# A change to a kernel

A Trainium2 kernel in Tile for eight cores. Each change is traced through the code before it is run; then its result is given, and at the end why.

## The inputs

From the reference program:

~~~python
D_MODEL = 1024
BATCH = 1
SEQ = 2048
DEPTH = 2
GRID_W = 64
CTX_LEN = 256
N_MIXERS = 2
BLK = 128
WINDOW = 128
ROPE_BASE = 10000.0
EPS = 1e-6
NEG_INF = -1e30
A_HEADS = 16
A_KV_HEADS = 4
A_GROUP = A_HEADS // A_KV_HEADS
A_HEAD_DIM = 64
A_WIDTH = A_HEADS * A_HEAD_DIM
A_KV_WIDTH = A_KV_HEADS * A_HEAD_DIM
A_IN = A_WIDTH + 2 * A_KV_WIDTH + A_WIDTH
B_HEADS = 16
B_NOPE = 64
B_ROPE = 32
B_V = 64
B_Q_RANK = 256
B_KV_RANK = 128
B_WIDTH = B_HEADS * B_V
B_IN = B_Q_RANK + B_KV_RANK + B_ROPE + B_WIDTH
kernel_name = "hybrid_swa_sink_mla_dit_prefix"
_drawn_inputs = setup_float32
def setup_float32(seed: int = 0) -> dict:
    key = jax.random.key(0)
    ks = jax.random.split(key, 24)
    f = jnp.float32
    D = D_MODEL
    def w(k, shape, fan_in):
        return jax.random.normal(k, shape, f) * fan_in ** -0.5
    def gain(k, n):
        return 1.0 + 0.02 * jax.random.normal(k, (n,), f)
    return {
        "x": jax.random.normal(ks[0], (BATCH, SEQ, D), f),
        "c": jax.random.normal(ks[1], (BATCH, D), f),
        "ctx": jax.random.normal(ks[2], (BATCH, CTX_LEN, D), f),
        "c_ctx": jax.random.normal(ks[3], (D,), f),
        "norm_g_0": gain(ks[4], D),
        "ada_w_0": w(ks[5], (D, 3 * D), D),
        "ada_b_0": 0.02 * jax.random.normal(ks[6], (3 * D,), f),
        "a_w_in_0": w(ks[7], (D, A_IN), D),
        "a_sinks_0": 0.5 * jax.random.normal(ks[8], (A_HEADS,), f),
        "a_w_o_0": w(ks[9], (A_WIDTH, D), A_WIDTH),
        "norm_g_1": gain(ks[10], D),
        "ada_w_1": w(ks[11], (D, 3 * D), D),
        "ada_b_1": 0.02 * jax.random.normal(ks[12], (3 * D,), f),
        "b_w_in_1": w(ks[13], (D, B_IN), D),
        "b_q_norm_1": gain(ks[14], B_Q_RANK),
        "b_w_uq_1": w(ks[15], (B_Q_RANK, B_HEADS * (B_NOPE + B_ROPE)), B_Q_RANK),
        "b_kv_norm_1": gain(ks[16], B_KV_RANK),
        "b_w_ukv_1": w(ks[17], (B_KV_RANK, B_HEADS * (B_NOPE + B_V)), B_KV_RANK),
        "b_w_o_1": w(ks[18], (B_WIDTH, D), B_WIDTH),
        "final_g": gain(ks[19], D),
    }
def setup_float32(seed=0):
    import zlib
    import numpy as np
    out = dict(_drawn_inputs(seed))
    spreads = {}
    factors = {'norm_g_0': 8.0,
     'ada_b_0': 3.583,
     'a_sinks_0': 8.0,
     'norm_g_1': 8.0,
     'ada_b_1': 4.819,
     'b_q_norm_1': 8.0,
     'b_kv_norm_1': 8.0,
     'final_g': 2.824}
    for name, (base, spread) in spreads.items():
        noise = np.random.default_rng([zlib.crc32(name.encode()), seed]).standard_normal(out[name].shape)
        drawn = base * np.exp(spread * noise) if base else spread * noise
        out[name] = __import__('jax').numpy.asarray(drawn.astype(out[name].dtype))
    for name, factor in factors.items():
        out[name] = (out[name] * factor).astype(out[name].dtype)
    return out
def setup_inputs():
    return {k: jnp.asarray(v).astype(jnp.bfloat16) for k, v in setup_float32(0).items()}
~~~

## The kernel

This version passes the check below. Parts that the changes do not touch are left out, as marked.

~~~python
import numpy as np
import ml_dtypes
import concourse.bass as bass
import concourse.tile as tile
from concourse import mybir
F16 = mybir.dt.float16
BF = mybir.dt.bfloat16
F32 = mybir.dt.float32
ACTF = mybir.ActivationFunctionType
ALU = mybir.AluOpType
AX = mybir.AxisListType
GROUPS = [list(range(8))]
ALL = ("core_a", "core_b", "hbm")
EPS = 1e-6
def input_shard_spec():
    return {
        "x": (None, ALL, None),
        "ctx": (None, ALL, None),
        "ada_w_0": (None, ALL),
        "ada_w_1": (None, ALL),
        "ada_b_0": (ALL,),
        "ada_b_1": (ALL,),
        "b_w_uq_1": (None, ALL),
        "b_w_ukv_1": (None, ALL),
    }
def _angles(rot_dim):
    nf = rot_dim // 4
    inv = 10000.0 ** (-np.arange(nf, dtype=np.float64) / nf)
    t = np.arange(2048)
    ar = (t // 64)[:, None] * inv
    ac = (t % 64)[:, None] * inv
    return np.concatenate([ar, ar, ac, ac], axis=-1)
def _tables():
# ... lines 34 to 43 left out
    for p in range(8):
# ... lines 45 to 49 left out
        mask[p, :, 0, 128:256] = right
        mask[p, :, 0, 256:384] = none if p == 0 else left
        mask[p, :, 1, 0:128] = left
        mask[p, :, 1, 256:384] = none if p == 7 else right
        mask[p, :, 0, 384:512] = left.T
        mask[p, :, 0, 512:640] = right.T
        mask[p, :, 1, 384:512] = none if p == 0 else left.T
        mask[p, :, 1, 512:640] = none if p == 7 else right.T
    b = _angles(32)
    cb, sb = np.cos(b), np.sin(b)
# ... lines 60 to 68 left out
def kernel(tc, ins, outs):
    nc = tc.nc
    V, A, G, T, S = nc.vector, nc.scalar, nc.gpsimd, nc.tensor, nc.sync
# ... lines 72 to 75 left out
    PSUM = bass.MemoryType.PSUM
    with (
        tc.tile_pool(name="k", bufs=1) as kp,
        tc.tile_pool(name="w", bufs=2) as wp,
        tc.tile_pool(name="ps", bufs=1, space=PSUM) as pp,
        tc.tile_pool(name="dr", bufs=1, space=bass.MemoryType.DRAM) as dp,
    ):
        A.preload_act_table_set("natural_log_exp_and_others")
        BANKS = dict(bk=6, po=1, fl=1)
        def acc(dt=F32, n=512, tag="bk"):
            return pp.tile([128, n], dt, tag=tag, name=tag, bufs=BANKS[tag])
        def rows(src):
            return src.rearrange("(r c) -> r c", c=128)
        vec = kp.tile([16, 128], BF, name="vec")
        S.dma_start(out=vec[0:8, :], in_=rows(ins["c"][0, :]))
        A.dma_start(out=vec[8:16, :], in_=rows(ins["c_ctx"][:]))
        adaw = [None, None]
        adaw[0] = kp.tile([128, 8, 384], BF, tag="s60", name="adaw0")
        S.dma_start(out=adaw[0][:], in_=ins["ada_w_0"][:, :].rearrange("(k p) c -> p k c", p=128))
        xall = kp.tile([128, 2, 1024], BF, tag="xall", name="xall")
        xc = kp.tile([32, 1024], BF, tag="xc", name="xc")
        vec2 = [kp.tile([n, 128], BF, name=f"vec2{i}") for i, n in enumerate((11, 14))]
# ... lines 98 to 105 left out
        A.dma_start(out=xall[:], in_=ins["x"][0].rearrange("(t p) d -> p t d", p=128))
        A.dma_start(out=xc[:], in_=ins["ctx"][0])
        id32 = kp.tile([128, 128], F32, name="id32")
        G.memset(id32[:], 1.0)
        G.affine_select(out=id32[:], in_=id32[:], pattern=[[-1, 128]], compare_op=ALU.is_equal, fill=0.0, base=0, channel_multiplier=1)
        idbf = kp.tile([128, 128], BF, name="idbf")
        G.tensor_copy(idbf[:], id32[:])
        id16 = kp.tile([128, 128], F16, name="id16")
        G.tensor_copy(id16[:], id32[:])
        pair = kp.tile([128, 128], F32, name="pair")
        G.tensor_copy(pair[:, 0:64], id32[:, 0:64])
        G.tensor_tensor(out=pair[:, 0:64], in0=pair[:, 0:64], in1=id32[:, 64:128], op=ALU.add)
        G.tensor_copy(pair[:, 64:128], pair[:, 0:64])
        ehot = kp.tile([128, 128], F16, name="ehot")
# ... lines 120 to 122 left out
        epst = kp.tile([128, 1], F32, name="epst")
        V.memset(epst[:], EPS)
        ones = kp.tile([128, 128], BF, name="ones")
        V.memset(ones[:], 1.0)
        ss = kp.tile([128, 3], F32, name="ss")
        V.memset(ss[:], 1.0)
        rs = kp.tile([128, 3], F32, name="rs")
        vecT = kp.tile([128, 25], F32, name="vecT")
        def vec_part(i):
            c0, n = ((0, 11), (11, 14))[i]
            vps2 = acc(BF, 1024, "po")
            T.transpose(vps2[:, 0:n], vec2[i][:], idbf[0:n, 0:n])
            V.tensor_copy(vecT[:, c0:c0 + n], vps2[:, 0:n])
        ada = kp.tile([128, 2, 2, 24], F32, name="ada")
        modA = kp.tile([128, 2, 2, 8], F32, name="modA")
        am = [kp.tile([128, 3, 2], F32, name=f"am{l}") for l in range(2)]
        def ada_mm(l):
            ps_ = acc(tag="fl")
            for t in range(3):
                for k in range(8):
                    T.matmul(ps_[:, t * 4:t * 4 + 4], lhsT=adaw[l][:, k, t * 128:(t + 1) * 128],
                             rhs=scT[:, k].rearrange("p a b -> p (a b)"), start=k == 0, stop=k == 7)
            p4 = ps_[:, 0:12].rearrange("p (t a b) -> p t a b", a=2, b=2)
            V.tensor_tensor(out=am[l][:], in0=p4[:, :, 0, :],
                            in1=vecT[:, ro[f"ada_b_{l}"]:ro[f"ada_b_{l}"] + 3].unsqueeze(2).to_broadcast([128, 3, 2]), op=ALU.add)
            V.tensor_tensor(out=am[l][:], in0=p4[:, :, 1, :], in1=am[l][:], op=ALU.add)
        def ada_ex(l):
            aG = kp.tile([128, 8, 6], F32, name=f"aG{l}")
            with tc.collective(replica_groups=GROUPS, shared_outs=[aG[:]], sems=1) as cc:
                inc = cc.remote_dma_broadcast_einops(aG[:], am[l][:].rearrange("p a b -> p (a b)"), remote_sem=cc.sems[0],
                                                     repeat="R p f -> S p R f")
                cc.wait_inc(cc.sems[0], inc, acquire=[aG[:]])
            V.tensor_copy(ada[:, l].rearrange("p c (s t) -> p s t c", t=3), aG[:].rearrange("p s (t c) -> p s t c", t=3))
            gT = vecT[:, ro[f"norm_g_{l}"]:ro[f"norm_g_{l}"] + 8].unsqueeze(1).to_broadcast([128, 2, 8])
            V.scalar_tensor_tensor(modA[:, l], ada[:, l, :, 8:16], 1.0, gT, ALU.add, ALU.mult)
        with tc.manual_schedule(engines={mybir.EngineType.Activation, mybir.EngineType.DVE}):
            vps = acc(BF, 1024, "po")
            T.transpose(vps[:, 0:16], vec[:], idbf[0:16, 0:16])
            cT = kp.tile([128, 16], F32, name="cT")
            V.tensor_copy(cT[:], vps[:, 0:16])
            se = kp.tile([128, 16], F32, name="se")
            A.activation(se[:], cT[:], ACTF.Exp, scale=-1.0)
            V.tensor_scalar(se[:], se[:], 1.0, None, ALU.add)
            V.reciprocal(se[:], se[:])
            V.tensor_mul(se[:], se[:], cT[:])
            scT = kp.tile([128, 8, 2, 2], F16, name="scT")
# ... lines 169 to 174 left out
            wkv = kp.tile([128, 8, 512], BF, tag="s8", name="wkv")
            V.tensor_copy(wkv[:, 0:8, 0:1], am[0][:, 0, 0:1].unsqueeze(1).to_broadcast([128, 8, 1]))
            junk = wp.tile([128, 1024], BF, tag="junk", name="junk")
            A.activation(junk[:], xall[:, 0, :], ACTF.Square, scale=1.0 / 32, accum_out=ss[:, 0:1])
            junk = wp.tile([128, 1024], BF, tag="junk", name="junk")
            V.tensor_tensor_reduce(out=junk[:], in0=xall[:, 1, :], in1=xall[:, 1, :], scale=1.0 / 1024, scalar=0.0,
                                   op0=ALU.mult, op1=ALU.add, accum_out=ss[:, 1:2])
            junk = wp.tile([128, 1024], BF, tag="junk", name="junk")
            A.activation(junk[:32], xc[:], ACTF.Square, scale=1.0 / 32, accum_out=ss[:32, 2:3])
            A.activation(rs[:], ss[:], ACTF.Ln, bias=epst[:])
            A.activation(rs[:], rs[:], ACTF.Exp, scale=-0.5)
        ada_ex(0)
        win = ins["a_w_in_0"][:, :].rearrange("(k p) c -> p k c", p=128)
        for hf in range(4):
            S.dma_start(out=wkv[:, hf * 2:hf * 2 + 2, :], in_=win[:, hf * 2:hf * 2 + 2, 1024:1536])
        wq = wp.tile([128, 8, 1024], BF, tag="wbig", name="wq", bufs=3)
# ... lines 191 to 197 left out
        dg = [kp.tile([128, 2, 128], F16, name=f"dg{i}") for i in range(3)]
# ... lines 199 to 202 left out
        hi = kp.tile([128, 8, 288], F16, tag="hlat", name="hi")
        lo = kp.tile([128, 8, 288], F16, tag="lo", name="lo")
# ... lines 205 to 208 left out
        uc = kp.tile([128, 8, 32], F32, tag="rb", name="uc")
        V.tensor_tensor(out=uc[:], in0=pyc[:, 0:256].rearrange("p (k c) -> p k c", k=8),
                        in1=modA[:, 0, 1, :].unsqueeze(2).to_broadcast([128, 8, 32]), op=ALU.mult)
        G.tensor_tensor(out=uc[:], in0=uc[:], in1=ada[:, 0, 1, 0:8].unsqueeze(2).to_broadcast([128, 8, 32]), op=ALU.add)
        G.tensor_copy(hi[:, :, 256:288], uc[:])
        G.tensor_tensor(out=lo[:, :, 256:288], in0=uc[:], in1=hi[:, :, 256:288], op=ALU.subtract)
        for kk in range(4):
# ... lines 216 to 222 left out
            for d in range(2):
                k = 2 * kk + d
                u_ = wp.tile([128, 256], F32, tag="sile", name="u", bufs=3)
                y_ = py_[:, d * 256:d * 256 + 256]
                if d == 0:
                    V.tensor_scalar(u_[:], y_, modA[:, 0, 0, k:k + 1], ada[:, 0, 0, k:k + 1], ALU.mult, ALU.add)
                    A.copy(hi[:, k, 0:256], u_[:])
                    G.tensor_tensor(out=lo[:, k, 0:256], in0=u_[:], in1=hi[:, k, 0:256], op=ALU.subtract)
                else:
                    A.activation(u_[:], y_, ACTF.Identity, scale=modA[:, 0, 0, k:k + 1], bias=ada[:, 0, 0, k:k + 1])
                    V.tensor_copy(hi[:, k, 0:256], u_[:])
                    V.tensor_tensor(out=lo[:, k, 0:256], in0=u_[:], in1=hi[:, k, 0:256], op=ALU.subtract)
        taba = kp.tile([128, 2, 256], F32, name="taba")
        sinkr = kp.tile([128, 16], BF, name="sinkr")
        sinkq = kp.tile([128, 2, 2], BF, name="sinkq")
        mask1 = kp.tile([128, 2, 640], BF, tag="m1", name="mask1")
        wg = wp.tile([128, 8, 1024], BF, tag="wbig", name="wg", bufs=3)
# ... lines 240 to 253 left out
        sinkb = kp.tile([128, 2, 4, 2], F32, name="sinkb")
        G.tensor_copy(sinkb[:].rearrange("p a i g -> p a g i"), sinkr[:].rearrange("p (a g i) -> p a g i", a=2, g=2))
        sinkqf = kp.tile([128, 2, 2], F32, name="sinkqf")
        G.tensor_copy(sinkqf[:], sinkq[:])
        shuf = [(i + 16) % 32 for i in range(32)]
        H = [slice(0, 64), slice(64, 128)]
        vA = kp.tile([128, 6, 4, 65], F16, name="vA")
# ... lines 261 to 263 left out
        for k in range(8):
            for t in range(2):
                for hl_, src in enumerate((hi, lo)):
                    T.matmul(pk[t][:, 0:288], lhsT=wkv[:, k, t * 128:(t + 1) * 128], rhs=src[:, k, :],
                             start=k == 0 and hl_ == 0, stop=k == 7 and hl_ == 1)
        for k in range(8):
            for b in range(2):
                T.matmul(pv_[:, b * 256:b * 256 + 256], lhsT=hi[:, k, b * 128:(b + 1) * 128], rhs=wkv[:, k, 256:512],
                         start=k == 0 and b == 0, stop=k == 7 and b == 1, skip_group_check=True)
        for k in range(8):
            T.matmul(pvc[0:32, 0:256], lhsT=hi[:, k, 256:288], rhs=wkv[:, k, 256:512], start=k == 0, stop=k == 7)
        vc = kp.tile([32, 256], F16, name="vc")
        A.copy(vc[:], pvc[0:32, 0:256])
        def rope(dst_hi, dst_lo, s_, f_):
            t1 = wp.tile([128, 2, 256], F32, tag="t1", name="t1")
            t2 = wp.tile([128, 2, 256], F32, tag="t2", name="t2")
            V.stream_shuffle(t2[:], f_[:], shuf)
            G.tensor_tensor(out=t1[:], in0=f_[:], in1=taba[:, 0, :].unsqueeze(1).to_broadcast([128, 2, 256]), op=ALU.mult)
            V.tensor_tensor(out=t2[:], in0=t2[:], in1=taba[:, 1, :].unsqueeze(1).to_broadcast([128, 2, 256]), op=ALU.mult)
            V.tensor_tensor(out=s_[:, :, 0:256], in0=t1[:], in1=t2[:], op=ALU.add)
            A.copy(dst_hi, s_[:])
            V.tensor_tensor(out=dst_lo, in0=s_[:], in1=dst_hi, op=ALU.subtract)
        KN = kp.tile([128, 2, 2, 288], F16, name="KN")
        kf = wp.tile([128, 2, 256], F32, tag="kf", name="kf")
        ks = wp.tile([128, 2, 288], F32, tag="ksum", name="ksum")
        for t in range(2):
            A.copy(kf[:, t, :], pk[t][:, 0:256])
            A.copy(ks[:, t, 256:288], pk[t][:, 256:288])
        vown = kp.tile([128, 2, 256], F16, name="vown")
        rope(KN[:, :, 0, :], KN[:, :, 1, :], ks, kf)
        A.copy(vown[:], pv_[:].rearrange("p (b c) -> p b c", b=2))
        KC = kp.tile([128, 2, 2, 32], F16, name="KC")
        G.tensor_copy(KC[:], KN[:, :, :, 256:288])
        G.tensor_copy(vA[:, 2:4, :, 0:64], vown[:].rearrange("p b (h d) -> p b h d", d=64))
        KG = kp.tile([128, 8, 128], F16, tag="s2", name="KG")
        vcd = dp.tile([8, 32, 256], F16, name="vcd")
        kxd = dp.tile([8, 128, 1152], F16, name="kxd")
        vxd = dp.tile([8, 128, 512], F16, name="vxd")
# ... lines 302 to 309 left out
        KX = kp.tile([128, 4, 256], F16, name="KX")
# ... lines 311 to 314 left out
        KH = kp.tile([128, 4, 256], F16, tag="s2b", name="KH")
# ... lines 316 to 321 left out
        QN = kp.tile([128, 8, 2, 288], F16, tag="QN", name="QN")
        QC = kp.tile([128, 2, 2, 128], F16, name="QC")
        def heads(t):
            return [t // 4 * 8 + t % 4, t // 4 * 8 + 4 + t % 4]
        nzs = [kp.tile([128, 2, 128], F16, name=f"nz{i}") for i in range(2)]
# ... lines 327 to 329 left out
        def pass1c(t):
            mc_ = wp.tile([128, 2, 2], F32, tag="mxc", name="mxc", bufs=3)
            st_["mxc", t] = mc_
            st_["mx", t] = wp.tile([128, 2, 2], F32, tag="mx", name="mx", bufs=3)
            s1 = [acc(), acc()]
            for qb in range(2):
                for hf in range(2):
                    T.matmul(s1[hf][:, qb * 256:qb * 256 + 256], lhsT=QN[H[hf], t, 0, qb * 128:(qb + 1) * 128], rhs=KX[H[hf], t // 4 * 2, :],
                             start=qb == 0, stop=qb == 1, skip_group_check=True)
            for hf in range(2):
                V.reduce_max(out=mc_[:, hf, :], in_=s1[hf][:].rearrange("p (q c) -> p q c", q=2), axis=AX.X)
            V.tensor_tensor(out=mc_[:], in0=mc_[:], in1=sinkb[:, t // 4, t % 4, :].unsqueeze(2).to_broadcast([128, 2, 2]), op=ALU.max)
        def pass1(t, qb):
            mx = st_["mx", t]
            s1 = [acc(), acc()]
            for part in range(2):
                for hf in range(2):
                    q_ = QN[H[hf], t, 0, qb * 128:(qb + 1) * 128]
                    if part == 0:
                        T.matmul(s1[hf][:, 0:256], lhsT=q_, rhs=KN[H[hf], t // 4, 0, 0:256], start=True, stop=False, skip_group_check=True)
                    else:
                        T.matmul(s1[hf][:, 256:384], lhsT=q_, rhs=KH[H[hf], t // 4 * 2, qb * 128:qb * 128 + 128], start=False, stop=True,
                                 skip_group_check=True)
            for hf in range(2):
                junk = wp.tile([128, 640], BF, tag="junk", name="junk")
                V.tensor_tensor_reduce(out=junk[:, 0:384], in0=s1[hf][:, 0:384], in1=mask1[:, qb, 0:384], scale=1.0,
                                       scalar=st_["mxc", t][:, hf, qb:qb + 1], op0=ALU.add, op1=ALU.max,
                                       accum_out=mx[:, hf, qb:qb + 1])
        def fin1(t):
# ... lines 359 to 362 left out
            es = wp.tile([128, 2, 2], F32, tag="es", name="es", bufs=3)
            V.tensor_tensor(out=es[:], in0=nzv, in1=sinkb[:, t // 4, t % 4, :].unsqueeze(2).to_broadcast([128, 2, 2]), op=ALU.add)
            A.activation(es[:], es[:], ACTF.Exp)
            st_["es", t] = es
            pm = acc()
            for qb in range(2):
                T.matmul(pm[:, qb * 128:(qb + 1) * 128], lhsT=nz[:, qb, :], rhs=id16[:], start=True, stop=True)
            MN = wp.tile([128, 256], F16, tag="MN", name="MN")
            A.copy(MN[:], pm[:, 0:256])
            st_["MN", t] = MN
        for tp in range(4):
            qf = wp.tile([128, 2, 256], F32, tag="kf", name="qf")
            s_ = wp.tile([128, 2, 288], F32, tag="ksum", name="qsum")
            for d in range(2):
                pq = acc()
                hs = heads(2 * tp + d)
                for k in range(8):
                    for hl_, src in enumerate((hi, lo)):
                        for hf in range(2):
                            T.matmul(pq[H[hf], 0:288], lhsT=wq[:, k, hs[hf] * 64:hs[hf] * 64 + 64], rhs=src[:, k, :],
                                     start=k == 0 and hl_ == 0, stop=k == 7 and hl_ == 1)
                A.mul(qf[:, d, :], pq[:, 0:256], 0.125)
                A.mul(s_[:, d, 256:288], pq[:, 256:288], 0.125)
# ... lines 386 to 388 left out
        adaw[1] = kp.tile([128, 8, 384], BF, tag="s60", name="adaw1")
        V.tensor_copy(adaw[1][:, 0, 0:1], KH[:, 0, 0:1])
        S.dma_start(out=adaw[1][:], in_=ins["ada_w_1"][:, :].rearrange("(k p) c -> p k c", p=128))
        woa = wp.tile([128, 8, 1024], BF, tag="wbig", name="woa", bufs=3)
# ... lines 393 to 399 left out
        wlat = kp.tile([128, 8, 416], BF, name="wlat")
        V.tensor_copy(wlat[:, 0, 0:1], QN[:, 6, 0, 0:1])
        S.dma_start(out=wlat[:], in_=winb[:, :, 0:416])
        wgb = wp.tile([128, 8, 1024], BF, tag="wbig", name="wgb", bufs=3)
        for hf in range(2):
            S.dma_start(out=wgb[:, :, hf * 512:(hf + 1) * 512], in_=winb[:, :, 416 + hf * 512:928 + hf * 512])
        silT = kp.tile([128, 8, 288], F16, tag="silT", name="silT")
        def silu_tile(dst, src, shape):
            x_ = wp.tile([128] + shape, F32, tag="ksum", name="silx")
            e_ = wp.tile([128] + shape, F32, tag="sile", name="sile", bufs=3)
            V.tensor_scalar(x_[:], src, -43.0, None, ALU.max)
            A.activation(e_[:], x_[:], ACTF.Exp, scale=-1.0)
            A.activation(e_[:], e_[:], ACTF.Ln, bias=1.0)
            A.activation(e_[:], e_[:], ACTF.Exp, scale=-1.0)
            G.tensor_tensor(out=dst, in0=x_[:], in1=e_[:], op=ALU.mult)
        def gate_a(t):
            pg = acc(tag="fl")
            hs = heads(t)
            for k in range(8):
                for hf in range(2):
                    T.matmul(pg[H[hf], 0:288], lhsT=wg[:, k, hs[hf] * 64:hs[hf] * 64 + 64], rhs=hi[:, k, :], start=k == 0, stop=k == 7)
            silu_tile(silT[:, t, :], pg[:, 0:288], [288])
        tabk = kp.tile([128, 2, 2, 32], F16, name="tabk")
        tabq = kp.tile([128, 2048], F16, name="tabq")
        wuq = kp.tile([128, 2, 2, 128], BF, name="wuq")
        wukv = kp.tile([128, 2, 128], BF, name="wukv")
        fgb = kp.tile([128, 512], BF, name="fgb")
# ... lines 427 to 441 left out
        xT = kp.tile([128, 8, 288], BF, tag="s46", name="xT")
        def make_xT():
            for k0, nk in [(0, 3), (3, 3), (6, 2)]:
                pt = acc(BF, 1024)
                for i in range(3):
                    for d in range(nk):
                        n = ntok[i]
                        T.transpose(pt[:, d * 288 + colof[i]:d * 288 + colof[i] + n], srcs[i][:, (k0 + d) * 128:(k0 + d + 1) * 128], idbf[:n, :n])
                V.tensor_copy(xT[:, k0:k0 + nk, :], pt[:, 0:nk * 288].rearrange("p (d c) -> p d c", c=288))
        ogT = kp.tile([128, 8, 288], F16, tag="s45", name="ogT")
        parts = [[("d", 0, 0, 256), ("d", 128, 0, 256)], [("c", 0, 0, 256), ("c", 128, 0, 256)],
                 [("h", 0, 0, 128), ("h", 128, 128, 128)]]
        def ktile(kind, t, hf, hl_, k0):
            a = t // 4
            if kind == "d":
                return KN[H[hf], a, hl_, k0:k0 + 128]
            return (KX if kind == "c" else KH)[H[hf], a * 2 + hl_, k0:k0 + 128]
        def pass2(t, pi):
            MN = st_["MN", t]
            s2 = [acc(), acc()]
            c0 = 0
            for kind, k0, q0, w in parts[pi]:
                for st in range(4):
                    for hf in range(2):
# ... lines 466 to 468 left out
                        r_ = [QN[H[hf], t, 0, q0:q0 + w], QN[H[hf], t, 1, q0:q0 + w], QN[H[hf], t, 0, q0:q0 + w], MN[H[hf], q0:q0 + w]][st]
                        T.matmul(o_, lhsT=l_, rhs=r_, start=st == 0 and c0 == 0, stop=st == 3 and pi == 1, skip_group_check=True)
                c0 += w
            st_["s2", t, pi] = s2
        def exps(t, pi):
            s2 = st_["s2", t, pi]
            w_ = 256 if pi == 2 else 512
            if pi != 1:
                m0 = 128 if pi == 0 else 0
                for hf in range(2):
                    T.matmul(s2[hf][:, m0:m0 + 256], lhsT=idbf[:], rhs=mask1[:, pi // 2, 384:640],
                             start=False, stop=True, skip_group_check=True)
            pe = wp.tile([128, 2, 512], BF, tag="peB", name="pe", bufs=6)
            for hf in range(2):
                A.activation(pe[:, hf, 0:w_], s2[hf][:, 0:w_], ACTF.Exp)
            st_["pe", t, pi] = pe
        def pv_a(t):
# ... lines 486 to 488 left out
            for hf in range(2):
                for qb in range(2):
                    u = hf * 2 + qb
                    blocks = [(1, qb * 128, 4), (1, 256 + qb * 128, 5), (0, qb * 128, 2), (0, 256 + qb * 128, 3), (2, qb * 128, qb)]
                    for bi, (pi, c_, kb) in enumerate(blocks):
                        T.matmul(po[:, u * 65:(u + 1) * 65], lhsT=pes[pi][:, hf, c_:c_ + 128], rhs=vA[:, kb, t // 4 * 2 + hf, :],
                                 start=u == 0 and bi == 0, stop=u == 3 and bi == 4, skip_group_check=True)
            po4 = po[:, 0:260].rearrange("p (u d) -> p u d", d=65)
            den = wp.tile([128, 4], F32, tag="den", name="den")
# ... lines 498 to 500 left out
            on = wp.tile([128, 2, 2, 64], F16, tag="on", name="on")
# ... lines 502 to 504 left out
        def tr_a(t):
            on = st_["on", t]
            pt = acc(F16, 1024)
            for qb in range(2):
                T.transpose(pt[:, qb * 128:(qb + 1) * 128], on[:, qb].rearrange("p h d -> p (h d)"), id16[:])
            V.tensor_tensor(out=ogT[:, t, 0:256], in0=pt[:, 0:256], in1=silT[:, t, 0:256], op=ALU.mult)
        cst = {}
        def ctx1(a):
            s1 = [acc(), acc()]
            mc = wp.tile([128, 2], F32, tag="mc", name="mc")
# ... lines 515 to 519 left out
            nmc = wp.tile([128, 128], F16, tag="nmc", name="nmc")
# ... lines 521 to 523 left out
            ec = wp.tile([128, 2], F32, tag="ec", name="ec")
            V.tensor_tensor(out=ec[:], in0=nv, in1=sinkqf[:, a, :], op=ALU.add)
            A.activation(ec[:], ec[:], ACTF.Exp)
            cst["nmc", a], cst["ec", a] = nmc, ec
        def ctx2(a):
            nmc = cst["nmc", a]
            pm = acc()
            T.matmul(pm[:, 0:128], lhsT=nmc[:], rhs=id16[:], start=True, stop=True)
            mcz = wp.tile([128, 128], F16, tag="mcz", name="mcz")
            A.copy(mcz[:], pm[:, 0:128])
            cst["mcz", a] = mcz
        def ctx3(a):
# ... lines 536 to 544 left out
            pe = wp.tile([128, 2, 256], BF, tag="pec", name="pec", bufs=1)
            for hf in range(2):
                A.activation(pe[:, hf, 0:256], s2[hf][:, 0:256], ACTF.Exp)
            cst["pe", a] = pe
        def ctx4(a):
            pe, ec = cst["pe", a], cst["ec", a]
            po = acc()
            for hf in range(2):
                for b in range(2):
                    T.matmul(po[:, hf * 65:hf * 65 + 65], lhsT=pe[:, hf, b * 128:b * 128 + 128], rhs=vA[:, 4 + b, a * 2 + hf, :],
                             start=hf == 0 and b == 0, stop=hf == 1 and b == 1, skip_group_check=True)
            po4 = po[:, 0:130].rearrange("p (u d) -> p u d", d=65)
            dc = wp.tile([128, 2], F32, tag="dc", name="dc")
# ... lines 558 to 560 left out
            onc = wp.tile([128, 2, 64], F16, tag="onc", name="onc")
            V.tensor_tensor(out=onc[:], in0=po4[:, :, 0:64], in1=dc[:].unsqueeze(2).to_broadcast([128, 2, 64]), op=ALU.mult)
            cst["onc", a] = onc
        def ctx5(a):
            onc = cst["onc", a]
            pt = acc(F16, 1024)
            T.transpose(pt[:, 0:128], onc[:].rearrange("p h d -> p (h d)"), id16[:])
            V.tensor_tensor(out=ogT[:, 4 * a:4 * a + 4, 256:288], in0=pt[:, 0:128].rearrange("p (t c) -> p t c", t=4),
                            in1=silT[:, 4 * a:4 * a + 4, 256:288], op=ALU.mult)
        gb = kp.tile([128, 1024], BF, tag="xc", name="gb")
        def make_gb():
            for half in range(2):
                pg = acc(tag="fl")
                for k in range(4):
                    n = half * 4 + k
                    gk = wp.tile([128, 1], F16, tag="gk", name="gk")
                    V.tensor_copy(gk[:], ada[:, 1, 0, 16 + n:17 + n])
                    T.matmul(pg[:, k * 128:(k + 1) * 128], lhsT=gk[:].to_broadcast([128, 128]), rhs=id16[:], start=True, stop=True)
                A.copy(gb[:, half * 512:(half + 1) * 512], pg[:, 0:512])
        sh16 = kp.tile([128, 2, 8], F16, name="sh16")
        shW = [kp.tile([128, 416], F32, name=f"shW{i}") for i in range(2)]
        def shift_lat(c):
            c0, n = (0, 128) if c == 0 else (256, 32)
            ps_ = acc(tag="fl")
            for k in range(8):
                T.matmul(ps_[:n, c0:416], lhsT=sh16[:, c, k:k + 1].to_broadcast([128, n]), rhs=wlat[:, k, c0:416], start=k == 0, stop=k == 7)
            A.copy(shW[c][:n, c0:416], ps_[:n, c0:416])
        shg = kp.tile([128, 8], F32, name="shg")
        def shift_gate():
            ps_ = acc(tag="fl")
            for t in range(8):
                for k in range(8):
                    T.matmul(ps_[:, t:t + 1], lhsT=wgb[:, k, t * 128:(t + 1) * 128], rhs=sh16[:, 0, k:k + 1], start=k == 0, stop=k == 7)
            V.tensor_copy(shg[:], ps_[:, 0:8])
# ... lines 595 to 650 left out
        wob = wp.tile([128, 8, 1024], BF, tag="wbig", name="wob", bufs=3)
        for hf in range(2):
            S.dma_start(out=wob[:, 4 * hf:4 * hf + 4, :], in_=ins["b_w_o_1"][512 * hf:512 * hf + 512, :].rearrange("(k p) c -> p k c", p=128))
        def scale_wob(k):
            G.tensor_tensor(out=wob[:, k, :], in0=wob[:, k, :], in1=gb[:], op=ALU.mult)
        gate16 = kp.tile([128, 2, 8], F32, name="gate16")
        V.tensor_scalar(gate16[:], ada[:, 0, :, 16:24], 16.0, None, ALU.mult)
        x1T = kp.tile([128, 8, 288], F32, tag="hlat", name="x1T")
        x1b = kp.tile([128, 8, 256], BF, tag="xall", name="x1b")
        x1m = kp.tile([128, 8, 288], F16, tag="lo", name="x1m")
        sq = kp.tile([128, 8, 288], BF, name="sq")
        pys = {}
        def out_a(n, ks):
            if ks[0] == 0:
                pys[n] = acc()
            for k in ks:
                T.matmul(pys[n][:, 0:288], lhsT=woa[:, k, n * 128:(n + 1) * 128], rhs=ogT[:, k, :], start=k == 0, stop=k == 7)
        with tc.manual_schedule(engines={mybir.EngineType.PE}):
# ... lines 669 to 671 left out
            for n in range(8):
                out_a(n, [7] if n < 5 else list(range(8)))
                py = pys[n]
                V.scalar_tensor_tensor(x1T[:, n, 0:256], py[:, 0:256], gate16[:, 0, n:n + 1], xT[:, n, 0:256], ALU.mult, ALU.add)
                V.scalar_tensor_tensor(x1T[:, n, 256:288], py[:, 256:288], gate16[:, 1, n:n + 1], xT[:, n, 256:288], ALU.mult, ALU.add)
                A.activation(x1m[:, n, 0:256], x1T[:, n, 0:256], ACTF.Copy, scale=modA[:, 1, 0, n:n + 1])
                V.tensor_scalar(x1m[:, n, 256:288], x1T[:, n, 256:288], modA[:, 1, 1, n:n + 1], None, ALU.mult)
                A.activation(sq[:, n, :], x1T[:, n, :], ACTF.Square, scale=1.0 / 32)
                G.tensor_copy(x1b[:, n, :], x1T[:, n, 0:256])
            ntk = [(128, 0), (128, 0), (32, 256)]
            ms = kp.tile([128, 3], F32, name="ms")
            V.memset(ms[:], 1.0)
            rn = kp.tile([128, 3], F32, name="rn")
            latf = kp.tile([128, 3, 416], F32, name="latf")
            ss2 = kp.tile([128, 3, 2], F32, name="ss2")
            V.memset(ss2[:], 1.0)
            rl = kp.tile([128, 3, 2], F32, name="rl")
            lat = kp.tile([128, 3, 416], F16, tag="s60", name="lat")
            mine = kp.tile([128, 800], F16, tag="s2", name="mine")
            minr = kp.tile([128, 288], F16, tag="s2b", name="minr")
            plat = {}
            def latents(i):
                n, c0 = ntk[i]
                pl = acc()
                for k in range(8):
                    T.matmul(pl[:n, c0:416], lhsT=x1m[:, k, i * 128:i * 128 + n], rhs=wlat[:, k, c0:416], start=k == 0, stop=k == 7)
                plat[i] = pl
            latents(2)
            pms = acc()
            for i in range(3):
                n = ntk[i][0]
                for k in range(8):
                    T.matmul(pms[:n, i:i + 1], lhsT=sq[:, k, i * 128:i * 128 + n], rhs=ones[:, 0:1], start=k == 0, stop=k == 7)
            V.tensor_copy(ms[:, 0:2], pms[:, 0:2])
            V.tensor_copy(ms[:32, 2:3], pms[:32, 2:3])
            A.activation(rn[:], ms[:], ACTF.Ln, bias=epst[:])
            A.activation(rn[:], rn[:], ACTF.Exp, scale=-0.5)
            latents(0)
            latents(1)
            pss = acc(tag="po")
            for k in range(8):
                T.matmul(pss[:, 0:256], lhsT=ones[:], rhs=sq[:, k, 0:256], start=k == 0, stop=k == 7)
            rb = kp.tile([128, 256], F32, tag="rb", name="rb")
            A.activation(rb[:], pss[:, 0:256], ACTF.Ln, bias=epst[:])
            A.activation(rb[:], rb[:], ACTF.Exp, scale=-0.5)
            sil1 = kp.tile([128, 8, 256], BF, tag="silT", name="sil1")
            xg = kp.tile([128, 8, 256], F32, tag="hlat", name="xg")
            def gate_b(t, tag):
                pg = acc(tag=tag)
                for k in range(8):
                    T.matmul(pg[:, 0:256], lhsT=wgb[:, k, t * 128:(t + 1) * 128], rhs=x1m[:, k, 0:256], start=k == 0, stop=k == 7)
                V.tensor_tensor(out=xg[:, t, :], in0=pg[:, 0:256], in1=rb[:], op=ALU.mult)
                V.tensor_scalar(xg[:, t, :], xg[:, t, :], shg[:, t:t + 1], -43.0, ALU.add, ALU.max)
            neg1 = kp.tile([128, 9], F32, name="neg1")
            V.memset(neg1[:, 8:9], -1.0)
            def silu_b(t, after):
                e_ = wp.tile([128, 256], F32, tag="sile", name="sile", bufs=3)
                A.copy(neg1[:, t:t + 1], after)
                A.copy(neg1[:, t:t + 1], neg1[:, 8:9])
                A.activation(e_[:], xg[:, t, :], ACTF.Exp, scale=neg1[:, t:t + 1])
                A.activation(e_[:], e_[:], ACTF.Ln, bias=1.0)
                A.activation(e_[:], e_[:], ACTF.Exp, scale=-1.0)
                G.tensor_tensor(out=sil1[:, t, :], in0=xg[:, t, :], in1=e_[:], op=ALU.mult)
            pkc, pkr = acc(F16, 1024), acc(F16, 1024)
            pcq = acc(F16, 1024)
            gate_b(0, "fl")
            for i in (2, 0, 1):
                n, c0 = ntk[i]
                V.scalar_tensor_tensor(latf[:n, i, c0:416], plat[i][:n, c0:416], rn[:n, i:i + 1], shW[i // 2][:n, c0:416], ALU.mult, ALU.add)
                junk = wp.tile([128, 1024], BF, tag="junk", name="junk")
                if i < 2:
                    A.activation(junk[:n, 0:256], latf[:n, i, 0:256], ACTF.Square, scale=1.0 / 16, accum_out=ss2[:n, i, 0:1])
                A.activation(junk[:n, 256:384], latf[:n, i, 256:384], ACTF.Square, scale=float(128 ** -0.5), accum_out=ss2[:n, i, 1:2])
                A.activation(rl[:, i], ss2[:, i], ACTF.Ln, bias=epst[:])
                A.activation(rl[:, i], rl[:, i], ACTF.Exp, scale=-0.5)
                if i < 2:
                    r1 = wp.tile([128, 32], F32, tag="r1", name="r1")
                    r2 = wp.tile([128, 32], F32, tag="r2", name="r2")
                    G.tensor_tensor(out=r1[:], in0=latf[:, i, 384:416], in1=tabk[:, i, 0, :], op=ALU.mult)
                    src4 = latf[:, i, 384:416].rearrange("p (a b c) -> p a b c", a=2, b=2)
                    tb4 = tabk[:, i, 1, :].rearrange("p (a b c) -> p a b c", a=2, b=2)
                    r24 = r2[:].rearrange("p (a b c) -> p a b c", a=2, b=2)
                    for b in range(2):
                        G.tensor_tensor(out=r24[:, :, b, :], in0=src4[:, :, 1 - b, :], in1=tb4[:, :, b, :], op=ALU.mult)
                    G.tensor_tensor(out=lat[:, i, 384:416], in0=r1[:], in1=r2[:], op=ALU.add)
                else:
                    G.tensor_copy(lat[:n, i, 384:416], latf[:n, i, 384:416])
                V.tensor_scalar(lat[:n, i, 256:384], latf[:n, i, 256:384], rl[:n, i, 1:2], None, ALU.mult)
                if i < 2:
                    V.tensor_scalar(lat[:n, i, 0:256], latf[:n, i, 0:256], rl[:n, i, 0:1], None, ALU.mult)
                T.transpose(pkc[:, i * 128:i * 128 + n], lat[:n, i, 256:384], id16[:n, :n])
                T.transpose(pkr[64:96, i * 128:i * 128 + n], lat[:n, i, 384:416], id16[:n, :n])
                if i < 2:
                    for k in range(2):
                        T.transpose(pcq[:, k * 256 + i * 128:k * 256 + i * 128 + 128], lat[:, i, k * 128:(k + 1) * 128], id16[:])
                gate_b(*{2: (1, "po"), 0: (2, "fl"), 1: (3, "po")}[i])
        mq = mine[:, 288:800].rearrange("p (c k t) -> p k c t", c=4, k=2)
        for k in range(2):
            V.tensor_scalar(mq[:, k], pcq[:, k * 256:(k + 1) * 256].rearrange("p (c t) -> p c t", c=4),
                            vecT[:, ro["b_q_norm_1"] + k:ro["b_q_norm_1"] + k + 1], None, ALU.mult)
        V.tensor_scalar(mine[:, 0:288], pkc[:, 0:288], vecT[:, ro["b_kv_norm_1"]:ro["b_kv_norm_1"] + 1], None, ALU.mult)
        A.copy(minr[64:96, :], pkr[64:96, 0:288])
        kvG = kp.tile([128, 8, 288], F16, tag="s45", name="kvG")
        cqG = kp.tile([128, 4096], F16, tag="s8", name="cqG")
        cqG0 = cqG[:, 0:1024].rearrange("p (s f) -> p s f", s=8)
        cqG1 = cqG[:, 1024:4096].rearrange("p (s f) -> p s f", s=8)
        kBt = kp.tile([128, 2, 8, 288], F16, tag="QN", name="kB")
        kB = [kBt[:, h] for h in range(2)]
        with tc.collective(replica_groups=GROUPS, shared_outs=[kvG[:], cqG0, cqG1, kBt[64:96, 0], kBt[64:96, 1]], sems=4) as cc:
            def send(dst, src, sm):
                return cc.remote_dma_broadcast_einops(dst, src, remote_sem=sm, repeat="R p f -> S p R f")
# ... lines 783 to 790 left out
        for t in range(4, 8):
            gate_b(t, "po" if t % 2 else "fl")
        for k in range(2):
            for a in range(2):
                G.tensor_scalar(wuq[:, k, :, 96 + a * 16:104 + a * 16], wuq[:, k, :, 72 + a * 16:80 + a * 16], -1.0, None, ALU.mult)
                G.tensor_copy(wuq[:, k, :, 104 + a * 16:112 + a * 16], wuq[:, k, :, 64 + a * 16:72 + a * 16])
        kvf = kvG[:].rearrange("p s t -> p (s t)")
        kf = [kB[h].rearrange("p s t -> p (s t)") for h in range(2)]
        vB = kp.tile([128, 18, 2, 65], BF, tag="s46", name="vB")
        V.memset(vB[:, :, :, 64:65], 1.0)
        for h in range(2):
            G.memset(kf[h][96:97, :], 1.0)
        scB = float(96.0 ** -0.5)
        qB = {}
        def make_q(c, h, tag="bk", eng=G):
            q_ = wp.tile([128, 512], F16, tag="qB", name="qB", bufs=4)
            pq = acc(tag=tag)
            for k in range(2):
                T.matmul(pq[:], lhsT=wuq[:, k, h, :], rhs=cqG0[:, :, k * 64:k * 64 + 64] if c == 0 else cqG1[:, :, c * 128 - 128 + k * 64:c * 128 - 64 + k * 64], start=k == 0, stop=k == 1)
            A.mul(q_[:], pq[:], scB)
            tq = tabq[:].rearrange("p (s t) -> p s t", s=8)
            qv = q_[:].rearrange("p (s t) -> p s t", s=8)
            r1 = wp.tile([128, 8, 64], F16, tag="t1", name="qr1")
            eng.tensor_tensor(out=r1[64:96], in0=qv[64:96], in1=tq[64:96, :, c * 64:(c + 1) * 64], op=ALU.mult)
            r2 = wp.tile([128, 8, 64], F16, tag="t2", name="qr2")
# ... lines 816 to 819 left out
        for g in range(5):
            c0, w = g * 512, 512 if g < 4 else 256
            pk = acc()
            pks.append((pk, c0, w))
# ... lines 824 to 826 left out
        for g, (pk, c0, w) in enumerate(pks):
            if g in (0, 2):
                V.tensor_copy(kf[0][0:64, c0:c0 + w], pk[0:64, 0:w])
            else:
                A.copy(kf[0][0:64, c0:c0 + w], pk[0:64, 0:w])
        for g, (pk, c0, w) in enumerate(pks):
            A.copy(kf[1][0:64, c0:c0 + w], pk[64:128, 0:w])
        make_q(0, 1)
        for g in range(5):
            nb = 4 if g < 4 else 2
            pv = acc()
            for b in range(nb):
                T.matmul(pv[:, b * 128:(b + 1) * 128], lhsT=kvf[:, (g * 4 + b) * 128:(g * 4 + b + 1) * 128], rhs=wukv[:, :, 64:128],
                         start=True, stop=True)
            A.copy(vB[:, g * 4:g * 4 + nb, :, 0:64], pv[:, 0:nb * 128].rearrange("p (b h d) -> p b h d", h=2, d=64))
        units = [(c, h) for c in range(4) for h in range(2)]
        groups = [list(range(4 * g, min(18, 4 * g + 4))) for g in range(5)]
        blocks = [(ui, qb) for ui in range(8) for qb in range(4)]
        pieces = [(blk, g) for blk in blocks for g in range(5)]
        mxs, nms = {}, {}
        nmz = [kp.tile([128, 128], F16, name=f"nmz{i}") for i in range(3)]
        for z in nmz:
            G.memset(z[:], 0.0)
        def pass1_piece(i):
            (ui, qb), g = pieces[i]
            c, h = units[ui]
            if g == 0:
                mxs[ui, qb] = wp.tile([128, 5], F32, tag="mxB", name="mxB", bufs=3)
            mxt = mxs[ui, qb]
            c0, w = g * 512, 512 if g < 4 else 256
            s1 = acc()
            T.matmul(s1[:, 0:w], lhsT=qB[c, h][0:96, qb * 128:(qb + 1) * 128], rhs=kf[h][0:96, c0:c0 + w], start=True, stop=True)
            V.reduce_max(out=mxt[:, g:g + 1], in_=s1[:, 0:w], axis=AX.X)
            if g == 4:
                nms[ui, qb] = nmz[(ui * 4 + qb) % 3]
                V.tensor_reduce(out=nms[ui, qb][:, 96:97], in_=mxt[:], axis=AX.X, op=ALU.max, negate=True)
        def pass1_fin(ui, qb):
            pm = acc()
            T.matmul(pm[:, 0:128], lhsT=nms[ui, qb][:], rhs=id16[:], start=True, stop=True)
            A.copy(qB[units[ui]][96:97, qb * 128:(qb + 1) * 128], pm[96:97, 0:128])
        fin_state = {}
        oAs = {}
        def final_send(c):
            oT = wp.tile([128, 512], BF, tag="kf", name="oTB")
            pt = acc(BF, 1024)
            for qb in range(4):
                T.transpose(pt[:, qb * 128:(qb + 1) * 128], fin_state[c][:, qb].rearrange("p h d -> p (h d)"), idbf[:])
            V.tensor_copy(oT[:], pt[:, 0:512])
            oA = wp.tile([128, 8, 64], BF, tag="oA", name="oA")
            with tc.collective(replica_groups=GROUPS, shared_outs=[oA[:]], sems=1) as cc:
                i0 = cc.remote_dma_broadcast_einops(oA[:], oT[:].rearrange("p (s t) -> p s t", s=8), remote_sem=cc.sems[0],
                                                    rearrange="R p S f -> S p R f")
                cc.wait_inc(cc.sems[0], i0, acquire=[oA[:]])
            oAs[c] = oA
        fch = {}
        def final_x1(c):
            py = acc(tag="fl")
            fch[c] = py
            for hf in range(2):
                for q4 in range(4):
                    T.matmul(py[hf * 64:(hf + 1) * 64, q4 * 128:(q4 + 1) * 128], lhsT=x1b[:, hf * 4 + q4, c * 64:(c + 1) * 64], rhs=idbf[:],
                             start=q4 == 0, stop=False, skip_group_check=True)
        def final_og(c):
            og = wp.tile([128, 8, 64], BF, tag="ksum", name="ogB")
            V.tensor_tensor(out=og[:], in0=oAs[c][:], in1=sil1[:, :, c * 64:(c + 1) * 64], op=ALU.mult)
            fch["og", c] = og
        def final_mm(c, k):
            py = fch[c]
            for hf in range(2):
                T.matmul(py[hf * 64:(hf + 1) * 64, :], lhsT=fch["og", c][:, k, :], rhs=wob[:, k, hf * 512:(hf + 1) * 512],
                         start=False, stop=k == 7, skip_group_check=True)
        def final_sq(c):
            junk = wp.tile([128, 1024], BF, tag="junk", name="junk")
            sf = wp.tile([128, 1], F32, tag="sf", name="sf")
            A.activation(junk[:, 0:512], fch[c][:], ACTF.Square, scale=1.0 / 32, accum_out=sf[:])
            fch["sf", c] = sf
        def final_out(c):
            py = fch[c][:]
            pf = acc()
            T.matmul(pf[:, 0:1], lhsT=pair[:], rhs=fch["sf", c][:], start=True, stop=True)
            rf = wp.tile([128, 1], F32, tag="rf", name="rf")
            A.activation(rf[:], pf[:, 0:1], ACTF.Ln, bias=epst[:])
            A.activation(rf[:], rf[:], ACTF.Exp, scale=-0.5)
            of = wp.tile([128, 512], BF, tag="junk", name="of")
            V.scalar_tensor_tensor(of[:], py, rf[:], fgb[:], ALU.mult, ALU.mult)
            oall = kp.tile([128, 8, 512], BF, tag="hlat", name="oall")
            cut = [slice(0, 64), slice(64, 128)]
            with tc.collective(replica_groups=GROUPS, shared_outs=[oall[q] for q in cut], sems=2) as cc:
                n_ = [cc.remote_dma_broadcast_einops(oall[q], of[q], remote_sem=sm, repeat="R p f -> S p R f") for q, sm in zip(cut, cc.sems)]
                for q, sm, i0 in zip(cut, cc.sems, n_):
                    cc.wait_inc(sm, i0, acquire=[oall[q]])
            ov = out[0].rearrange("(s c t) (f d) -> c f t s d", c=4, t=64, f=2)
            for hf in range(2):
                S.dma_start(out=ov[c, hf], in_=oall[hf * 64:(hf + 1) * 64])
        def finish(ui):
            c, h = units[ui]
            po = pos.pop(ui)
            if h == 0:
                fin_state[c] = wp.tile([128, 4, 2, 64], BF, tag="onB", name="onB")
            po4 = po[:, 0:260].rearrange("p (u d) -> p u d", d=65)
            den = wp.tile([128, 4], F32, tag="den", name="den")
            V.reciprocal(den[:].unsqueeze(2), po4[:, :, 64:65])
            V.tensor_tensor(out=fin_state[c][:, :, h, :], in0=po4[:, :, 0:64], in1=den[:].unsqueeze(2).to_broadcast([128, 4, 64]), op=ALU.mult)
        pos = {}
        pend = []
        def step_pv():
            ui, qb, g, pe = pend.pop(0)
            if (qb, g) == (0, 0):
                pos[ui] = acc(tag="po")
            for j, kb in enumerate(groups[g]):
                T.matmul(pos[ui][:, qb * 65:(qb + 1) * 65], lhsT=pe[:, j * 128:(j + 1) * 128], rhs=vB[:, kb, units[ui][1], :],
                         start=kb == 0 and qb == 0, stop=kb == 17 and qb == 3, skip_group_check=True)
            if (qb, g) == (3, 4):
                finish(ui)
        LEAD, FIRST = 11, 7
        SILU_AT = [(0, 8), (0, 14), (0, 19), (1, 2), (1, 9), (1, 15), (2, 2), (2, 7)]
        done = [FIRST]
        with tc.manual_schedule(engines={mybir.EngineType.PE}):
            for i in range(FIRST):
                pass1_piece(i)
            pass1_fin(0, 0)
            for ui, (c, h) in enumerate(units):
                for kb in range(20):
                    qb, g = kb // 5, kb % 5
                    s2 = acc()
                    w = len(groups[g]) * 128
                    for j, k_ in enumerate(groups[g]):
                        T.matmul(s2[:, j * 128:(j + 1) * 128], lhsT=kf[h][0:97, k_ * 128:(k_ + 1) * 128], rhs=qB[c, h][0:97, qb * 128:(qb + 1) * 128],
                                 start=True, stop=True)
                    pe = wp.tile([128, 512], BF, tag="peB", name="peB", bufs=6)
                    A.activation(pe[:, 0:w], s2[:, 0:w], ACTF.Exp)
                    step = ui * 20 + kb
                    for _ in range(2):
                        if done[0] < min(160, step + LEAD + 1):
                            pass1_piece(done[0])
                            done[0] += 1
                    if g == 2:
                        nb = ui * 4 + qb + 1
                        if nb < 32:
                            pass1_fin(*blocks[nb])
                    if kb == (1 if h == 0 else 4) and ui + 2 < 8:
                        make_q(*units[ui + 2])
                    if kb < 3 or kb > 4:
                        for _ in range(2 if kb in (5, 6) else 1):
                            if len(pend) >= 3:
                                step_pv()
                    pend.append((ui, qb, g, pe))
                    if (ui, kb) in SILU_AT:
                        silu_b(SILU_AT.index((ui, kb)), nms[ui, qb][:, 96:97])
                    if ui == 0 and kb % 3 == 0:
                        scale_wob(kb // 3)
                    if ui == 1 and kb == 7:
                        scale_wob(7)
                    if h == 0 and ui > 0:
                        if kb == 5:
                            final_send(c - 1)
                        if kb == 14:
                            final_og(c - 1)
                        if kb == 17:
                            final_x1(c - 1)
                            for k in range(8):
                                final_mm(c - 1, k)
                    if h == 1 and ui > 1:
                        if kb == 0:
                            final_sq(c - 1)
                        if kb == 2:
                            final_out(c - 1)
            while pend:
                step_pv()
        final_x1(3)
        final_send(3)
        final_og(3)
        for k in range(8):
            final_mm(3, k)
        final_sq(3)
        final_out(3)
~~~

## The check

Each version is built for the chip and then run in the instruction-level simulator with its race detector on. The run must end, and the outputs must be finite and agree with the reference within bounds. A version can fail by a data race, a semaphore race, a deadlock, NaN or inf, wrong values, a read of memory that it has not written, or a refusal by the build. The simulator fills memory that was never written with NaN and refuses most reads of bytes that still belong to an earlier tile. Tile gives a tile its slot at its first write; tiles of one tag take their slots in the order in which the code first writes them, while other ready work may be reordered; a deadlock over slots is found when the kernel is built. The race detector takes semaphore waits and drains, with what follows from them, as order. Queue order serves between TensorE's matmuls and transposes, except in the row-tile case below; on another engine it does not order a compute instruction's write after an earlier compute instruction's read, whatever the distance. It also counts as data races, when nothing orders them, two engines on one PSUM bank and 32-partition quadrant, reads included; two matmuls from different row tiles of one tiling mode into one bank and quadrant; and two Pool instructions in which different Q7 cores both read or both write the same 16 partitions, the cores being counted from each operand's start partition. A wait on an engine's compute instruction covers its earlier compute instructions. Most reads of SBUF or PSUM bytes last written under another tensor's name are refused, padding included.

## Change 1, to the kernel above

~~~diff
--- before.py
+++ after.py
@@ -724,14 +724,19 @@
                 V.tensor_scalar(xg[:, t, :], xg[:, t, :], shg[:, t:t + 1], -43.0, ALU.add, ALU.max)
             neg1 = kp.tile([128, 9], F32, name="neg1")
             V.memset(neg1[:, 8:9], -1.0)
-            def silu_b(t, after):
-                e_ = wp.tile([128, 256], F32, tag="sile", name="sile", bufs=3)
-                A.copy(neg1[:, t:t + 1], after)
-                A.copy(neg1[:, t:t + 1], neg1[:, 8:9])
-                A.activation(e_[:], xg[:, t, :], ACTF.Exp, scale=neg1[:, t:t + 1])
-                A.activation(e_[:], e_[:], ACTF.Ln, bias=1.0)
-                A.activation(e_[:], e_[:], ACTF.Exp, scale=-1.0)
-                G.tensor_tensor(out=sil1[:, t, :], in0=xg[:, t, :], in1=e_[:], op=ALU.mult)
+            sb_ = {}
+            def silu_b(c, stage, after):
+                xv = xg[:, :, c * 64:(c + 1) * 64]
+                if stage == 0:
+                    sb_[c] = wp.tile([128, 8, 64], F32, tag="kf", name="sileb")
+                    A.copy(neg1[:, c:c + 1], after)
+                    A.copy(neg1[:, c:c + 1], neg1[:, 8:9])
+                    A.activation(sb_[c][:], xv, ACTF.Exp, scale=neg1[:, c:c + 1])
+                elif stage == 1:
+                    A.activation(sb_[c][:], sb_[c][:], ACTF.Ln, bias=1.0)
+                else:
+                    A.activation(sb_[c][:], sb_[c][:], ACTF.Exp, scale=-1.0)
+                    G.tensor_tensor(out=sil1[:, :, c * 64:(c + 1) * 64], in0=xv, in1=sb_[c][:], op=ALU.mult)
             pkc, pkr = acc(F16, 1024), acc(F16, 1024)
             pcq = acc(F16, 1024)
             gate_b(0, "fl")
@@ -909,7 +914,7 @@
             A.activation(rf[:], rf[:], ACTF.Exp, scale=-0.5)
             of = wp.tile([128, 512], BF, tag="junk", name="of")
             V.scalar_tensor_tensor(of[:], py, rf[:], fgb[:], ALU.mult, ALU.mult)
-            oall = kp.tile([128, 8, 512], BF, tag="hlat", name="oall")
+            oall = wp.tile([128, 8, 512], BF, tag="wbig", name="oall", bufs=3)
             cut = [slice(0, 64), slice(64, 128)]
             with tc.collective(replica_groups=GROUPS, shared_outs=[oall[q] for q in cut], sems=2) as cc:
                 n_ = [cc.remote_dma_broadcast_einops(oall[q], of[q], remote_sem=sm, repeat="R p f -> S p R f") for q, sm in zip(cut, cc.sems)]
@@ -939,7 +944,6 @@
             if (qb, g) == (3, 4):
                 finish(ui)
         LEAD, FIRST = 11, 7
-        SILU_AT = [(0, 8), (0, 14), (0, 19), (1, 2), (1, 9), (1, 15), (2, 2), (2, 7)]
         done = [FIRST]
         with tc.manual_schedule(engines={mybir.EngineType.PE}):
             for i in range(FIRST):
@@ -971,8 +975,8 @@
                             if len(pend) >= 3:
                                 step_pv()
                     pend.append((ui, qb, g, pe))
-                    if (ui, kb) in SILU_AT:
-                        silu_b(SILU_AT.index((ui, kb)), nms[ui, qb][:, 96:97])
+                    if h == 0 and kb in (8, 12, 16):
+                        silu_b(c, kb // 4 - 2, nms[ui, qb][:, 96:97])
                     if ui == 0 and kb % 3 == 0:
                         scale_wob(kb // 3)
                     if ui == 1 and kb == 7:
~~~

### Trace

1. The diff, hunk by hunk.
- Hunk 1: `silu_b(t, after)` becomes `silu_b(c, stage, after)`. It touches tile `sileb` [128,8,64] F32 in pool `wp`, tag "kf" (two slots by default), the dict `sb_`, columns `neg1[:, c:c+1]`, and column slices of `xg` and `sil1`. Tag "sile" loses eight tiles.
- Hunk 2: `oall` moves from `kp` tag "hlat" (one slot) to `wp` tag "wbig", `bufs=3`.
- Hunk 3: the list `SILU_AT` goes.
- Hunk 4: the call site now runs at `h == 0 and kb in (8, 12, 16)` with `kb // 4 - 2`.
- No PSUM tile and no explicit semaphore changes.

2. Call schedule. `units` is (c, h) for c in 0..3, so h == 0 at ui = 0, 2, 4, 6. Values of `kb // 4 - 2`: 8 gives 0, 12 gives 1, 16 gives 2. Each c therefore gets stages 0, 1, 2 in order, twelve calls in all. Chunks 0..3 at `c * 64:(c + 1) * 64` cover the 256 columns of `sil1` for all eight t, as the eight old calls did.

3. Does `nms[ui, qb]` exist at each call? It is evaluated on every stage. `done` starts at 7, gains at most 2 per step, and is capped at step + 12: steps 0 to 4 give 9, 11, 13, 15, 16, after which it is step + 12. At step 8 (ui 0, qb 1) done is 20 and the needed piece is 9. At kb 12 (qb 2) done is 24, needed 14. At kb 16 (qb 3) done is 28, needed 19. For ui = 6, kb 16, step 136, done is 148, needed piece 6·20 + 19 = 139. No KeyError arises.

4. Is the gating operand finite and ordered? `A.copy(neg1[:, c:c + 1], after)` reads column 96 of an `nmz` tile, written by `V.tensor_reduce(... negate=True)`, and the next line overwrites it with `neg1[:, 8:9]`, set to -1.0 by `V.memset`. The block that next rewrites that `nmz` tile is three later: at step 8 it is block 4, whose g == 4 piece is 24, not yet issued. The dependency is tracked by Tile, which emits the waits. The scale is -1.0 when `Exp` reads it. Columns 0..3 do not meet column 8.

5. Who writes `xg` before `xv` is read? `gate_b(t, ...)` writes `xg[:, t, :]` in full, 256 columns, with the second `V.tensor_scalar` clamping at -43.0. t = 0, 2, 1, 3 run in the latent section, and `for t in range(4, 8)` covers the rest, all before the unit loop. A slice over all t therefore depends on eight writers, and none of them waits for anything in `silu_b`.

6. Operands. `xv` is [128, 8, 64] with step 256 between t, partitions from dim 0 alone. `sb_[c][:]` is [128, 8, 64]. Both activations are SBUF to SBUF, F32. The `G.tensor_tensor` reads two F32 SBUF operands and writes the BF16 `sil1` slice; no PSUM is involved, so Pool's ban on PSUM, which the Trainium skill states, is not touched. Full 128-partition operands starting at 0 keep each Q7 core on its own sixteen partitions. Values: exp(43) is about 4.7e18, finite in F32; Ln of it plus 1 is about 43; Exp of its negative gives the sigmoid. The arithmetic matches the old one element by element.

7. Tag "kf", two slots. Largest earlier tile: `kf`/`qf` [128,2,256] F32, 2048 bytes; `sileb` is 8·64·4 = 2048 bytes; no growth. Order of first writes after the `qf` tiles: sileb0 (ui 0), oTB0 (ui 2, kb 5), sileb1 (ui 2, kb 8), oTB1, sileb2, oTB2, sileb3 (ui 6), oTB3 (after the loop). Could a live `sileb` block an `oTB`? sileb(c) ends at kb 16 of ui = 2c with the Pool multiply, one full unit before oTB(c) at ui = 2c + 2. sileb1 needs one slot while oTB0 may still be sending; the other was sileb0's, freed at ui 0. The rebinding `kf = [kB[h]...]` changes only a Python name. This closes.

8. Is each `sil1` chunk written before its read? `final_og(c - 1)` runs at ui = 2c, kb 14 and reads columns of chunk c - 1, written at ui = 2c - 2, kb 16. `final_og(3)` follows the loop; chunk 3 was written at ui 6, kb 16. Chunk c is written at kb 16 of the very unit in which `final_og(c - 1)` reads at kb 14, but those are different columns. `sil1` takes tag "silT" after `silT`'s last reader in `tr_a`/`ctx5`, now only later.

9. Why `oall` leaves "hlat": `xg` is now read until ui 6, kb 16, while `final_out(0)` comes at ui 3, kb 2. With one slot, `oall` would have waited on `xg` there; the move removes that. "hlat" keeps `hi`, `x1T`, `xg`, with `x1T` still its largest at 9216 bytes, so no space change.

10. Tag "wbig", three slots of 16 KiB; `oall` is 8·512·2 = 8192 bytes. Order: wq, wg, woa, wgb, wob, oall0, oall1, oall2, oall3. By ui 3, wq, wg and woa are finished (`out_a` ends before the unit loop), and wgb's last reader is `gate_b(7)`. So wob holds one slot and two are free: oall0 and oall1 fit.

11. Does oall2 (ui 7, kb 2) get a slot while wob lives on? wob is read until `final_mm(3, 7)` after the loop. Tile takes slots from a free pool at first write. oall0's readers are the two `S.dma_start(out=ov[c, hf], ...)` of chunk 0, which wait on nothing later, so its slot returns and oall2 can take it; oall3 likewise takes oall1's or oall2's.

12. Suspicion: under strict rotation oall2 would be given wob's slot. Would that be a cycle? wob's release needs `final_mm(3)`, which needs `final_og(3)`, `oA` of chunk 3 and the "fl" bank. The bank is freed once `V.scalar_tensor_tensor(of[:], py, ...)` has read it; that writes `of`, not `oall`. `oA` has its own tag. A cycle would also need the send of chunk 3 held behind oall2's collective. Tile's free pool makes this case not arise.

13. Remote writes into `oall`. `shared_outs=[oall[q] for q in cut]` still names both 64-partition halves, `wait_inc(..., acquire=[oall[q]])` still precedes the output DMAs, and the semaphores are unchanged. All 128 partitions × 8 × 512 are written under the name `oall` before `ov` is sent. Earlier readers of the slot (TensorE on woa and wgb, the SP DMAs on an older `oall`) are tile releases which the first write waits for. A rotating tile as shared output is also what `oA` in `wp` uses.

14. Removed waits: the eight old `sile` tiles reused slots of `u`/`silx`; nothing else relied on them. `SILU_AT` has no remaining use. New ACT neighbours are `A.activation(pe...)` and `A.copy` in `pass1_fin`; they touch other tiles. The in-place Exp, Ln, Exp chain on `sb_[c]` is same-engine read-after-write, where Tile supplies semaphores.

15. Weighing. No read precedes its write, no shape or space changes for the worse, and no PSUM access is new. The riskiest new access is oall2 in "wbig" while wob is live; it is closed by the free-pool allocation and by oall0's release after its two `S.dma_start` lines. A build-time slot deadlock there is the remaining doubt. The forecast is a pass.

Verdict before the run: it passes the check (chance of passing: 83 in 100).

### Result

The version passed the check.

## Why change 1 passed

A near version deadlocked:

~~~text
concourse.bass_interp.DeadlockException: Deadlock detected!
Tile oall_3918 (needed by I-3919, InstRemoteDMABroadcastHostgenTriggerAnt from kernel.py::919) is waiting for a slot of tag 'hlat' of pool 'k' (bufs=1); all of that tag's slots are held by xg_2626.
If the tiles on a line above must be live at the same time, raise bufs= for their tag or give some of them another tag.
Core 0, ins I-3921, InstRemoteDMABroadcastHostgenTriggerAnt from kernel.py::920 deadlocked waiting for instruction I-3919, InstRemoteDMABroadcastHostgenTriggerAnt from kernel.py::919 to complete in instruction I-3921
[cut]
~~~

From that version to this one:

~~~diff
--- before.py
+++ after.py
@@ -915,5 +915,5 @@
             of = wp.tile([128, 512], BF, tag="junk", name="of")
             V.scalar_tensor_tensor(of[:], py, rf[:], fgb[:], ALU.mult, ALU.mult)
-            oall = kp.tile([128, 8, 512], BF, tag="hlat", name="oall")
+            oall = wp.tile([128, 8, 512], BF, tag="wbig", name="oall", bufs=3)
             cut = [slice(0, 64), slice(64, 128)]
             with tc.collective(replica_groups=GROUPS, shared_outs=[oall[q] for q in cut], sems=2) as cc:
~~~

The risk is the lifetime of `xg`. In the earlier kernel its last reader came at `(2, 7)` of `SILU_AT`, before `final_out(0)` at ui 3, kb 2, so `oall` could follow `xg` in the one slot of "hlat". The new `silu_b(3, 2, ...)` reads `xg` at ui 6, kb 16. The near version keeps `oall` in "hlat", and its message says so: `oall_3918` waits for a slot "held by xg_2626", and I-3921 waits for I-3919.

The rest of the cycle is not printed. Likely, later sends wait behind that collective: `final_send(1)` gives no `oAs[1]`, `final_og(1)` stalls, and `final_mm(1, k)` at ui 4 stops TensorE in its fixed order, so the `nms` that gates `silu_b(3, ...)` never comes.

`oall = wp.tile([128, 8, 512], BF, tag="wbig", name="oall", bufs=3)` breaks it. By ui 3 only `wob` among the printed "wbig" tiles still has work ahead, so two slots serve `oall`. They come from a free pool, as Tile documents, so the third `oall`, at ui 7, need not take the slot of `wob`. The rule comes from the message and the code: a tile cannot take a slot whose holder's last reader depends on that tile's own work. Neither version was run on a chip.

The trace in hindsight. The forecast was right. Step 9 decided it: `xg` outlives ui 3, so `oall` cannot share the one slot of "hlat" with it; the near message confirms it. Steps 10 to 12 close the new tag, and the pass settles their doubt about the third `oall` beside `wob`. Step 12 rested on free-pool allocation.

Step 5 is false: "t = 0, 2, 1, 3 run"; i in (2, 0, 1) gives t = 1, 2, 3 after `gate_b(0, "fl")`, so 0, 1, 2, 3. Step 14 is false: "reused slots of `u`/`silx`"; `silx` has tag "ksum", and "sile" holds `u` and the `e_` of `silu_tile`. Two counts are also wrong: step 5 names "the second `V.tensor_scalar`", but `gate_b` has only one, after a `V.tensor_tensor`; step 6 says "Both activations", but the new `silu_b` has three, Exp, Ln and Exp. None of these touches the verdict.

To carry over. When readers of a tile in a one-slot tag are moved later in a fixed TensorE order, find the next tile of the same tag and check that its first write does not come before those readers. If it moves to another tag, count that tag's slots still held at each of its first writes.
